# A change to a kernel

A Trainium2 kernel in raw Bass. Each change is traced through the code before it is run; then its result is given, and at the end why.

## The inputs

From the reference program:

~~~python
D_MODEL = 1024
BATCH = 1
SEQ = 512
DEPTH = 2
M_HEADS = 4
M_HEAD_DIM = 256
M_WIDTH = M_HEADS * M_HEAD_DIM
M_CHUNK = 128
CONV_WIDTH = 5
ATT_SLOTS = 8
ATT_HEAD_DIM = 64
ATT_PATTERNS = ((128, 1), (512, 4), (2048, 16))
N_PATTERNS = 3
ATT_HEADS = ATT_SLOTS * N_PATTERNS
ATT_WIDTH = ATT_HEADS * ATT_HEAD_DIM
ATT_OUT = ATT_SLOTS * ATT_HEAD_DIM
D_FF = -(-8 * D_MODEL // (3 * 256)) * 256
DN_ALPHA = (2 * DEPTH) ** 0.25
DN_BETA = (8 * DEPTH) ** -0.25
LN_EPS = 1e-5
NEG = -1e30
IN_SECTIONS = (2 * M_WIDTH, M_WIDTH, M_WIDTH, 4 * M_HEADS, 3 * ATT_WIDTH, 2 * D_MODEL)
N_IN = sum(IN_SECTIONS)
HEAD_DIM = 64
EPS = 1e-6
LRU_WIDTH = D_MODEL // 2
LRU_BLOCKS = 8
LRU_BLOCK = LRU_WIDTH // LRU_BLOCKS
LRU_CONV = 4
LRU_C = 8.0
SB_HEADS = 8
SB_WIDTH = SB_HEADS * HEAD_DIM
Q_BLOCK = 128
N_EVEN_SPLITS = 5
SWA_HEADS = D_MODEL // HEAD_DIM
SWA_KV_HEADS = 4
SWA_GROUP = SWA_HEADS // SWA_KV_HEADS
WINDOW = 128
D_FF_2 = 2816
FFN_CONV = 3
N_EVEN = (DEPTH + 1) // 2
def setup_inputs(seed=0):
    out = dict(first_inputs(seed))
    for name, value in second_inputs(seed + 1).items():
        if name != "x":
            out[name + "_2"] = value
    return out
def setup_inputs(seed=0):
    import zlib
    import numpy as np
    out = dict(_drawn_inputs(seed))
    spreads = {}
    factors = {'conv_w': 5.983,
     'conv_b': 64.0,
     'gn_w': 8.0,
     'b_ada': 5.513,
     'norm_mix_g_2': 8.0,
     'norm_ffn_g_2': 7.621,
     'ev_conv_b_2': 4.595,
     'ev_ba_2': 8.0,
     'ev_bx_2': 8.0,
     'ev_qn_g_2': 8.0,
     'ev_kn_g_2': 21.799,
     'od_qn_g_2': 24.319,
     'od_kn_g_2': 28.196,
     'od_sinks_2': 64.0,
     'ffn_conv_b_2': 8.0}
    for name, (base, spread) in spreads.items():
        noise = np.random.default_rng([zlib.crc32(name.encode()), seed]).standard_normal(out[name].shape)
        drawn = base * np.exp(spread * noise) if base else spread * noise
        out[name] = __import__('jax').numpy.asarray(drawn.astype(out[name].dtype))
    for name, factor in factors.items():
        out[name] = (out[name] * factor).astype(out[name].dtype)
    return out
~~~

## The kernel

This version passes the check below. Parts that the changes do not touch are left out, as marked.

~~~python
from collections import deque
from contextlib import ExitStack
import numpy as np
import concourse.bass as bass
from concourse import mybir
from concourse.alu_op_type import AluOpType as ALU
F32 = mybir.dt.float32
F32R = mybir.dt.float32r
ACT = mybir.ActivationFunctionType
AX = mybir.AxisListType
S = 512
D = 1024
NT = D // 128
FF = 2816
FT = FF // 128
ALPHA = float(4 ** 0.25)
LN_EPS = 1e-5
RMS_EPS = 1e-6
NEG = -1e30
SLOPES = [float(np.float32(2.0) ** np.float32(-8.0 * h / 24)) for h in range(1, 25)]
OFF = [0, 512, 896, 1152, 1280]
NRAW, NSPLIT, AHEAD = 5, 4, 3
CH = 1024
KB = 1024
BASE = 16512
ARENA = BASE + 112 * KB + 256
C_ID, C_ONE, C_TRI, C_ND1, C_ND2, C_GI, C_COL = 0, 128, 256, 384, 512, 640, 672
C_SEL = 680
NCONST = C_SEL + 512
def shape_constants():
# ... lines 31 to 49 left out
    for b in range(4):
        key = 128 * b - 64 + w
        dist = np.abs(p + 64 - w)
        ok = (dist <= 64) & (key >= 0) & (key < S)
        nd0[:, 256 * b:256 * b + 256] = np.where(ok, -1.0 * dist, -1e33)
# ... lines 55 to 69 stand in the diff
    return plan, at
class Null:
    shape = ()
    def __getitem__(self, _):
        return self
    def rearrange(self, *_, **__):
        return self
    def bitcast(self, _):
        return self
    def unsqueeze(self, _):
        return self
    def to_broadcast(self, _):
        return self
class Queues:
# ... lines 84 to 87 left out
    def wait(self, eng, *tokens):
        need = {}
        stack = list(tokens)
        while stack:
            t = stack.pop()
            if t is None:
                continue
            if isinstance(t, list):
                stack += t
            else:
                need[t[0]] = max(need.get(t[0], 0), t[1])
        for s, v in need.items():
            if self.seen[eng].get(s, 0) < v:
                self.seen[eng][s] = v
                self.q[eng].append((s, v, None))
    def op(self, eng, fn, *tokens, sem=None, by=1):
        self.wait(eng, *tokens)
# ... lines 105 to 109 left out
    def now(self):
        return [(e, self.count[e]) for e in ("pe", "act", "dve", "pool") if self.count.get(e)]
class Ring:
    def __init__(self, tiles, tokens=()):
        self.free = deque((t, list(tokens)) for t in tiles)
    def get(self):
        t, w = self.free.popleft()
        return t, w
    def put(self, t, *tokens):
        self.free.append((t, list(tokens)))
def program(nc, A, out, order):
    dry = order is None
    Q = Queues()
# ... lines 123 to 127 left out
    def dma(fn, sem, *w):
        return Q.op("sp", fn, *w, sem=sem, by=16)
    def at(name, kb, shape, dt=F32, base=ARENA):
        if dry:
            return Null()
        n = names[name] = names.get(name, 0) + 1
        return nc.alloc_sbuf_tensor_at(f"{name}_{n}", list(shape), dt, offset=base + int(kb * KB))
    def ring(name, kb, n, width, dt=F32, tokens=(), base=ARENA):
        step = width * 4 / KB
        return Ring([at(f"{name}{i}", kb + i * step, [128, width], dt, base) for i in range(n)], tokens)
# ... lines 138 to 140 left out
    H = at("H", 52, [128, NT, S], F32, BASE)
    UH = at("UH", 68, [128, NT, S], F32R, BASE)
    UL = at("UL", 84, [128, NT, S], F32R, BASE)
    CO = at("CO", 100, [128, NCONST], F32, BASE)
    plan, nvec = vec_plan()
    ngrp = -(-nvec // 128)
# ... lines 147 to 149 left out
    AD = at("AD", cb, [128, 4, 48], F32, BASE)
    cb += 0.75
    SM = at("SM", cb, [128, 160], F32, BASE)
    cb += 0.625
    ST = at("ST", cb, [128, 3, 2, 4, 8], F32, BASE)
    cb += 0.75
    CL = at("CL", cb, [128, 4, 4, 4], F32, BASE)
    cb += 0.25
    EM = at("EM", cb, [128, 2, 4, 4], F32, BASE)
# ... lines 159 to 161 left out
    ident = CO[:, C_ID:C_ID + 128]
# ... lines 163 to 167 left out
    def vec(name, i, j, n=1):
        a = plan[(name, i)][0] + j
        return VT[:, a:a + n]
    PS = Ring([Null()] * 8 if dry else [nc.psum_tensor(f"ps{i}", [128, 512], F32).__enter__() for i in range(8)])
    def mm(o, l, r, start, stop, *w, inc=False, skip=False):
        return pe(lambda e: e.matmul(o, l, r, start=start, stop=stop, skip_group_check=skip), *w, inc=inc)
    def tr(o, i, idn, *w, inc=False):
        return pe(lambda e: e.transpose(o, i, idn), *w, inc=inc)
    def copy(eng, o, i, *w):
        if eng == "act":
            return act(lambda e: e.activation(o, i, ACT.Copy), *w)
        return Q.op(eng, lambda e: e.tensor_copy(o, i), *w)
    def af(o, i, f, *w, **k):
        return act(lambda e: e.activation(o, i, f, **k), *w)
    def tt(o, a, b, op, *w, eng="dve"):
        return Q.op(eng, lambda e: e.tensor_tensor(o, a, b, op), *w)
    def ts(o, a, s1, s2, op0, op1, *w, eng="dve"):
        if s2 is None:
            return Q.op(eng, lambda e: e.tensor_scalar(o, a, s1, None, op0), *w)
        return Q.op(eng, lambda e: e.tensor_scalar(o, a, s1, s2, op0, op1), *w)
    def stt(o, a, s, b, op0, op1, *w):
        return dve(lambda e: e.scalar_tensor_tensor(out=o, in0=a, scalar=s, in1=b, op0=op0, op1=op1), *w)
    def recip(o, i, *w):
        return dve(lambda e: e.reciprocal(o, i), *w)
# ... lines 192 to 198 left out
    def load(i):
        split, name, lay, k0, kn, c0, cw = order[i]
        slot = i % NRAW
        W = A[name][lay]
        src = W[k0 * 128:(k0 + kn) * 128, c0:c0 + cw].rearrange("(t p) n -> p t n", p=128)
        dst = raws[slot][:, 0:kn * cw].rearrange("p (t n) -> p t n", t=kn)
        tok = dma(lambda e: e.dma_start(dst, src), f"w{slot}", raw_free[slot])
# ... lines 206 to 213 left out
        raw, hi, lo = raws[c["slot"]], his[s], los[s]
        t1 = copy("act", hi[:, 0:n], raw[:, 0:n], c["tok"], sp_free[s])
        t2 = tt(lo[:, 0:n], raw[:, 0:n], hi[:, 0:n].bitcast(F32), ALU.subtract, t1, sp_free[s], eng="pool")
        raw_free[c["slot"]] = [t2]
        raw_done.add(i)
        c.update(hi=hi, lo=lo, s=s, w1=[t1], w2=[t2])
    st["nsplit"] = 0
    def pump(i):
        j = st["nsplit"]
        while True:
            while st["load"] < len(order) and (st["load"] < NRAW or (st["load"] - NRAW) in raw_done):
                load(st["load"])
                st["load"] += 1
            if j > min(i + AHEAD, len(order) - 1) or j >= st["load"]:
                break
            if order[j][0]:
                if sp_open[st["split"] % NSPLIT]:
                    break
                splitw(j)
            j += 1
        st["nsplit"] = j
    def weights(spec):
        i = st["get"]
        st["get"] += 1
        if dry:
            used.append(spec)
            return {"i": i, "hi": Null(), "lo": Null(), "raw": Null(), "w1": [], "w2": [], "tok": None}
        assert order[i] == spec
        pump(i)
        c = chunk[i]
        c["i"] = i
        if not spec[0]:
            c["raw"] = raws[c["slot"]]
        else:
            assert "hi" in c
        return c
    def weights_done(c, tok):
        if dry:
            return
        if "s" in c:
            sp_open[c["s"]] = False
            sp_free[c["s"]] = [tok]
        else:
            raw_free[c["slot"]] = [tok]
            raw_done.add(c["i"])
    def mm3(o, wh, wl, xh, xl, first, last, wtok, xtok):
# ... lines 260 to 281 stand in the diff
            c = weights((True, name, lay, k0, 2, c0, 512))
            for kt in range(2):
                k = k0 + kt
                for (cols, m), (bank, bw) in zip(blocks, banks):
                    o = bank[0:m, :]
                    wh, wl = (c[x][:, kt * 512:(kt + 1) * 512] for x in ("hi", "lo"))
# ... lines 288 to 293 left out
    def hilo(hi, lo, src, w, eng="dve"):
        t1 = copy("act", hi, src, w)
        t2 = tt(lo, src, hi.bitcast(F32), ALU.subtract, t1, w, eng=eng)
        return t1, t2
    CS = SM[:, 0:16]
    cs_tok = []
    def ada_units():
        free = []
# ... lines 302 to 308 stand in the diff
                        w, k = c["raw"][:, kt * 512:(kt + 1) * 512], CS[:, cc + k0 + kt:cc + k0 + kt + 1]
                        if k0 + kt == 0:
                            t = ts(ACC[:, :], w, k, None, ALU.mult, None, c["tok"], t)
                        else:
                            t = stt(ACC[:, :], w, k, ACC[:, :], ALU.mult, ALU.add, c["tok"], t)
                    weights_done(c, t)
                    yield
                bank, bw = PS.get()
# ... lines 317 to 323 stand in the diff
                    ad_done.add((blk, q // 4))
                yield
    ad_done = set()
# ... lines 327 to 329 left out
        for _ in range(n):
            if next(fill, 1) == 1:
                break
    def need_ada(blk, part):
        while (blk, part) not in ad_done:
            next(fill)
# ... lines 336 to 354 stand in the diff
            elif name in ("conv_w", "ffn_conv_w_2", "ev_conv_w_2"):
                src = A[name][i].rearrange("a (r p) -> (a r) p", p=128)
            else:
                src = A[name][i].rearrange("(r p) -> r p", p=128)
            r = 0
            while r < nr:
# ... lines 361 to 367 stand in the diff
        bg_tok = dma(lambda e, i=i: e.dma_start(BG[:, i:i + 1], A["b_gates"][i].rearrange("(a b) -> a b", b=1)), "c3")
# ... lines 369 to 384 stand in the diff
    skb_tok = copy("dve", SKB, bank[:, 0:16], tok)
    PS.put(bank, skb_tok)
    C8 = SM[:, 52:56]
    t = stt(C8, vec("ev_lam_2", 0, 0, 4), -1.0, vec("ev_lam_2", 0, 0, 4), ALU.mult, ALU.min, vt_tok)
    t = af(C8, C8, ACT.Exp, t)
    t = af(C8, C8, ACT.Ln, t, bias=1.0)
    LM = SM[:, 56:60]
    t1 = ts(LM, vec("ev_lam_2", 0, 0, 4), -1.0, 0.0, ALU.mult, ALU.max, vt_tok)
    t = tt(C8, C8, LM, ALU.add, t, t1)
    c8_tok = ts(C8, C8, 8.0, None, ALU.mult, None, t)
    QG = SM[:, 60:64]
# ... lines 396 to 422 stand in the diff
    def spread(cols, Dt, lhs, w):
        t = tt(Dt[:, :, :], ident.unsqueeze(1).to_broadcast([128, 4, 128]),
               cols.unsqueeze(2).to_broadcast([128, 4, 128]), ALU.mult, w)
        bank, bw = PS.get()
        tok = mm(bank[:, :], lhs, Dt[:, :, :].rearrange("p a b -> p (a b)"), True, True, t, bw, inc=True)
        return bank, tok
# ... lines 429 to 434 stand in the diff
        sq, R, w0 = norm_tiles()
        pm, tok = mean
        if mod:
            blk, jsc, jsh, part = mod
            ta = [need_ada(blk, p) for p in part]
            ta = ts(S1, ad(blk, jsc), 1.0, None, ALU.add, None, ta, w0)
            tb = tt(B1, S1, b, ALU.mult, ta)
            mt = tt(B1, B1, ad(blk, jsh), ALU.add, tb)
        gt = ts(GB, b, keep, None, ALU.mult, None, w0)
        vb, vw = PS.get()
        for kt in range(NT):
            t = stt(H[:, kt, :], pm[:, :], -1.0 / D, H[:, kt, :], ALU.mult, ALU.add, tok, htok[kt])
            htok[kt] = t
            s, sw = sq.get()
            t = af(s[:, :], H[:, kt, :], ACT.Square, t, sw)
            vt = total(vb, vw, s[:, :], kt, NT, t)
            sq.put(s, vt)
# ... lines 452 to 502 stand in the diff
        while tasks or live:
            if tasks:
                live.append(tasks.popleft())
            live = [g for g in live if next(g, live) is not live]
            step(len(tasks))
    def first_attention(lay, ut):
        w0 = Q.now()
# ... lines 510 to 549 left out
        def head(g, h):
# ... lines 551 to 554 left out
            W = 256 if g == 0 else 128
            V = VA[g % 2]
# ... lines 557 to 629 left out
        L = lins()
# ... lines 631 to 635 left out
        yt = []
        def tail():
            RR = at("RR", 70, [8, 3, 2, S])
            MI = at("MI", 82, [8, 2, S])
# ... lines 640 to 665 left out
            for j in range(4):
# ... lines 667 to 674 left out
                yt.append(list(hilo(YBH[:, j, :], YBL[:, j, :], NUM[:, 0, j, :], [t, w0])))
                yield
        return YBH, YBL, yt, tail()
    def first_mlstm(lay, ut, tail):
# ... lines 679 to 685 stand in the diff
        box = {}
        def gates():
            bank, tok = lin_tile("w_in", lay, 4096, NT, UH, UL, ut)
            t = af(Z16[0:16, :], bank[0:16, :], ACT.Identity, tok, bg_tok, w0, bias=BG[:, lay:lay + 1])
            PS.put(bank, t)
            for j in range(4):
                t1 = dma(lambda e, j=j: e.dma_start(G4[:, j, :], Z16[4 * j:4 * j + 4, :]), "c5", t, w0)
            box["g"] = t1
            yield
        def lins():
# ... lines 696 to 705 left out
            for h in range(4):
                made[h] = []
                for i, f0 in enumerate((2 * h, 2 * h + 1, 8 + 2 * h, 9 + 2 * h)):
# ... lines 709 to 717 left out
                    t = ts(q[:, :], pad[:, 0:512], vec("conv_w", lay, f0, 1), vec("conv_b", lay, f0, 1),
                           ALU.mult, ALU.add, t, qw)
                    for k in range(1, 5):
                        t = stt(q[:, :], pad[:, k:k + 512], vec("conv_w", lay, 16 * k + f0, 1), q[:, :],
                                ALU.mult, ALU.add, t)
# ... lines 723 to 764 stand in the diff
        PD = [at("PF", 32, [128, 1280]), at("PB", 37, [128, 1280])]
# ... lines 766 to 775 stand in the diff
        def head(h):
            while len(made.get(h, ())) < 4:
                next(L, None)
            qk = made[h]
            nt_ = []
            for d in range(2):
                bank, bw = PS.get()
                tok = mm(bank[:, :], CO[0:4, h:h + 1].to_broadcast([4, 128]), NR[:, d, :], True, True,
                         nt, bw, inc=True)
                t = copy("act", NA[d][:, :], bank[:, :], tok, rel["NA"])
                PS.put(bank, t)
                nt_.append(t)
            ptk = [[], []]
            pd_free = rel["PD"]
            for sb in range(4):
                bank, bw = PS.get()
# ... lines 792 to 794 left out
                for d in range(2):
                    c0, c1 = (sb * 128, 512) if d == 0 else (0, sb * 128 + 128)
# ... lines 797 to 853 left out
            for v in range(2):
                b0, t0 = nb[(0, v)]
                b1, t1 = nb[(1, v)]
                x, xw = xr_.get()
                ta = tt(HV[v][:, :], b0[:, :], NB[0][:, :], ALU.mult, t0, nt_, rel["HV"])
                tb_ = tt(x[:, :], b1[:, :], NB[1][:, :], ALU.mult, t1, nt_, xw)
                PS.put(b0, ta)
                PS.put(b1, tb_)
# ... lines 862 to 887 stand in the diff
                if h:
                    next(tasks[h - 1], None)
                if h < 4:
# ... lines 891 to 896 left out
    def first_block(lay, ut, htok):
        YBH, YBL, ybt, tail = first_attention(lay, ut)
        YA, yat = first_mlstm(lay, ut, tail)
        w0 = Q.now()
        YAH, YAL = at("YAH", 32, [128, NT, S], F32R), at("YAL", 48, [128, NT, S], F32R)
        SH, SL = at("SH", 16, [128, NT, S], F32R), at("SL", 64, [128, NT, S], F32R)
        sg = ring("sg", 80, 6, 512, tokens=w0)
        yt = []
# ... lines 905 to 913 left out
        w1 = Q.now()
        stk = []
        for m in range(NT):
# ... lines 917 to 928 left out
                r.append((s, t))
            t = tt(r[0][0][:, :], r[0][0][:, :], r[1][0][:, :], ALU.add, r[0][1], r[1][1])
            sg.put(r[1][0], t)
# ... lines 932 to 938 stand in the diff
        sg = ring("fg", 88, 3, 520, tokens=w0)
# ... lines 940 to 946 stand in the diff
                t = copy("act", s[:, 2:514], bank[:, :], tok, sw)
                PS.put(bank, t)
                x, xw = sg.get()
                t = ts(x[:, 0:512], s[:, 0:512], vec("ffn_conv_w_2", lay, m, 1), vec("ffn_conv_b_2", lay, m, 1),
                       ALU.mult, ALU.add, t, z, xw)
                for k in (1, 2):
                    t = stt(x[:, 0:512], s[:, k:k + 512], vec("ffn_conv_w_2", lay, 22 * k + m, 1), x[:, 0:512],
                            ALU.mult, ALU.add, t)
                sg.put(s, t)
                s = x
                t = af(s[:, 0:512], s[:, 0:512], ACT.Silu, t)
# ... lines 958 to 970 stand in the diff
        for t_, (x, xt) in enumerate(zip(tiles, toks)):
            s, sw = tmp.get()
            t = af(s[:, 0:512], x, ACT.Square, xt, sw)
            tok = mm(bank[0:8, :], CO[:, C_GI + 8 * t_:C_GI + 8 * t_ + 8], s[:, 0:512], t_ == 0, t_ == n - 1,
                     t, bw, inc=True)
# ... lines 976 to 989 left out
    def even_layer(ut, htok):
        w0 = Q.now()
        YH, YL = at("YH", 0, [128, NT, S], F32R), at("YL", 16, [128, NT, S], F32R)
        XR, GR = at("XR", 32, [128, 4, S]), at("GR", 40, [128, 4, S])
        QK = at("QK", 48, [128, 8, S])
        V = at("V", 64, [128, 4, 512])
        BD = at("BD", 72, [128, 2, 4, 128])
        RG = [at(f"RG{i}", 76 + 2 * i, [8, S]) for i in range(2)]
# ... lines 998 to 1000 left out
        for a, wn in enumerate(("ev_wa_2", "ev_wx_2")):
            for par in range(2):
                src = A[wn][0].rearrange("(t x) k j -> x k t j", x=2)[par]
                bd_tok = dma(lambda e, a=a, par=par, src=src: e.dma_start(
                    BD[64 * par:64 * par + 64, a, :, 64 * par:64 * par + 64], src), "c6", t)
        yt = [None] * 8
# ... lines 1007 to 1014 stand in the diff
                qt.append(t)
            G = lin_rows("ev_w_in_2", 0, 2048, [(slice(128 * b, 128 * b + 128), 128) for b in range(4)], UH, UL, ut)
            next(G)
# ... lines 1018 to 1029 left out
                bank, tok = lin_tile("ev_w_in_2", 0, 128 * i, NT, UH, UL, ut)
# ... lines 1031 to 1041 left out
                bank, tok = lin_tile("ev_w_in_2", 0, 512 + 128 * i, NT, UH, UL, ut)
# ... lines 1043 to 1075 left out
        L, R = lins(), lru()
        while next(L, L) is not L:
            next(R, None)
        for _ in R:
            pass
        nq, nk = nqk
        w1 = Q.now()
        zr = Ring([at(f"zs{i}", (32, 37, 42, 72)[i], [128, 1280]) for i in range(4)], w1)
        spr = Ring([at(f"sp{i}", 77 + 5 * i, [128, 1280]) for i in range(3)], w1)
        box = {}
# ... lines 1086 to 1136 left out
        for h in range(8):
            if h < 7:
                next(hs[h + 1])
            next(hs[h])
            if h < 6:
# ... lines 1142 to 1148 stand in the diff
        QT = at("QT", 32, [128, NT, S])
        KT_ = at("KT", 48, [128, 2, 640])
        V = at("OV", 53, [128, 4, 256])
# ... lines 1152 to 1154 left out
        pts = ring("op", 83, 2, 1024, tokens=w0)
        RG = at("ORG", 91, [8, S])
        tmp = ring("otmp", 93, 1, 512, tokens=w0)
# ... lines 1158 to 1166 stand in the diff
                kt.append([t, z])
            kn = head_norm([KT_[:, i, 128:640] for i in range(2)], kt, QG[:, 3:4], tmp, RG, 4, w0)
            next(kn)
            cs = [weights((True, "od_w_in_2", 0, 4 * i, 4, 1280, 256)) for i in range(2)]
# ... lines 1171 to 1196 left out
                    bank, tok = lin_tile("od_w_in_2", 0, 128 * i, NT, UH, UL, ut)
# ... lines 1198 to 1222 left out
        def head(h):
# ... lines 1224 to 1241 left out
            t = ts(mx, mx, SKB[:, h:h + 1], -1.0, ALU.max, ALU.mult, t, skb_tok)
            t0 = af(ex, mx, ACT.Exp, t, wm, bias=SKB[:, h:h + 1])
            for b in range(4):
# ... lines 1245 to 1251 stand in the diff
            for b in range(4):
# ... lines 1253 to 1258 stand in the diff
                bank, bw = PS.get()
                lo_ = 1 if half == 0 else 0
                for n in range(lo_, 4):
                    c0 = 512 * half + 128 * n
# ... lines 1263 to 1272 left out
            for b in range(4):
                for n in range(2):
                    if b == 0 and n == 0:
                        continue
                    last = mm(pv[po:po + 64, b * 128:(b + 1) * 128], V[:, b - 1 + n, kv * 64:(kv + 1) * 64],
                              p[:, 256 * b + 128 * n:256 * b + 128 * n + 128], n == 0 or b == 0, n == 1,
                              et, vt, pw, inc=b == 3 and n == 1)
            pts.put(p, last)
            if x:
                u = hilo(YH[:, i, :], YL[:, i, :], pv[:, :], [last, w0])
                PS.put(pv, *u)
# ... lines 1284 to 1290 stand in the diff
    ta = ts(S1, ad(0, 1), 1.0, None, ALU.add, None, ta)
    ut, htok = [], []
    for kt in range(NT):
        bank, bw = PS.get()
        for b in range(4):
            tok = tr(bank[:, b * 128:(b + 1) * 128], X0[:, b, kt * 128:(kt + 1) * 128], ident, xn_tok, bw, inc=b == 3)
        s, sw = sq.get()
        t1 = ts(s[:, :], bank[:, :], S1[:, kt:kt + 1], ad(0, 0, kt, 1), ALU.mult, ALU.add, tok, ta, sw)
# ... lines 1299 to 1304 left out
    for lay in range(2):
        mean = first_block(lay, ut, htok)
        ut = norm_ln(htok, mean, vec("ln1_g", lay, 0, 8), vec("ln1_b", lay, 0, 8), ALPHA, (lay, 4, 3, (1, 2)))
        mean = ffn(lay, ut, htok, lay, False)
# ... lines 1309 to 1320 stand in the diff
        tt_ = []
        for half in range(2):
            bank, bw = PS.get()
            for i in range(4):
                kt = 4 * half + i
                tok = tr(bank[:, i * 128:(i + 1) * 128], H[:, kt, b * 128:(b + 1) * 128], ident, htok[kt], bw,
                         inc=i == 3)
# ... lines 1328 to 1331 left out
    Q.wait("sp", done)
# ... lines 1333 to 1336 left out
def emit(nc, Q):
    with ExitStack() as ctx:
        sems = {s: ctx.enter_context(nc.semaphore(f"s_{s}")) for s in Q.count}
# ... lines 1340 to 1374 left out
    arrays, A = {}, {}
# ... lines 1376 to 1379 left out
        A[name] = nc.dram_tensor(f"in_{name}", a.shape, _mybir.dt.from_np(a.dtype), kind="ExternalInput").ap()
# ... lines 1381 to 1385 left out
~~~

## The check

Each version is built for the chip and then run in the instruction-level simulator with its race detector on. The run must end, and the outputs must be finite and agree with the reference within bounds. A version can fail by a data race, a semaphore race, a deadlock, NaN or inf, wrong values, a read of memory that it has not written, or a refusal by the build. The simulator fills memory that was never written with NaN and refuses most reads of bytes that still belong to an earlier tile. The race detector takes semaphore waits and drains, with what follows from them, as order. Queue order serves between TensorE's matmuls and transposes, except in the row-tile case below; on another engine it does not order a compute instruction's write after an earlier compute instruction's read, whatever the distance. It also counts as data races, when nothing orders them, two engines on one PSUM bank and 32-partition quadrant, reads included; two matmuls from different row tiles of one tiling mode into one bank and quadrant; and two Pool instructions in which different Q7 cores both read or both write the same 16 partitions, the cores being counted from each operand's start partition. A wait on an engine's compute instruction covers its earlier compute instructions. Most reads of SBUF or PSUM bytes last written under another tensor's name are refused, padding included.

## Change 1, to the kernel above

~~~diff
--- before.py
+++ after.py
@@ -55,15 +55,17 @@
         ok = (w > p) & (w <= p + 128) & ((w >= 128) | (b > 0))
         swa[:, 256 * b:256 * b + 256] = np.where(ok, 0.0, NEG)
     return c, nd0, swa
-VECS = [("b_ada", 48, 2), ("conv_w", 80, 2), ("conv_b", 16, 2), ("gn_w", 8, 2),
+VECS = [("c", 8, 1), ("c_2", 8, 1), ("b_ada", 48, 2), ("conv_w", 80, 2), ("conv_b", 16, 2), ("gn_w", 8, 2),
         ("ln1_g", 8, 2), ("ln1_b", 8, 2), ("ln2_g", 8, 2), ("ln2_b", 8, 2),
-        ("c", 8, 1), ("c_2", 8, 1), ("ada_b_2", 48, 2), ("norm_mix_g_2", 8, 2),
+        ("ada_b_2", 48, 2), ("norm_mix_g_2", 8, 2),
         ("norm_ffn_g_2", 8, 2), ("ev_conv_w_2", 16, 1), ("ev_conv_b_2", 4, 1), ("ev_ba_2", 4, 1),
         ("ev_bx_2", 4, 1), ("ev_lam_2", 4, 1), ("ffn_conv_w_2", 66, 2), ("ffn_conv_b_2", 22, 2),
         ("ev_qn_g_2", 1, 1), ("ev_kn_g_2", 1, 1), ("od_qn_g_2", 1, 1), ("od_kn_g_2", 1, 1)]
 def vec_plan():
     at, plan = 0, {}
     for name, rows, n in VECS:
+        if name == "conv_w":
+            at = 128
         for i in range(n):
             plan[(name, i)] = (at, rows)
             at += rows
@@ -260,22 +262,25 @@
         mm(o, wh, xh, first, False, wtok[0], xtok)
         mm(o, wh, xl, False, False)
         return mm(o, wl, xh, False, last, wtok[1], inc=last)
-    def lin_tile(name, lay, c0, KT, XH, XL, xtok):
+    def lin_tiles(tiles, KT, XH, XL, xtok):
         filler(1)
-        bank, bw = PS.get()
+        banks = [PS.get() for _ in tiles]
+        toks = [None] * len(tiles)
         for k0 in range(0, KT, 8):
             kn = min(8, KT - k0)
-            c = weights((True, name, lay, k0, kn, c0, 128))
-            Q.wait("pe", bw)
+            cs = [weights((True, name, lay, k0, kn, c0, 128)) for name, lay, c0 in tiles]
             for kt in range(kn):
                 k = k0 + kt
-                last = kt == kn - 1
-                mm(bank[:, :], c["hi"][:, kt * 128:(kt + 1) * 128], XH[:, k, :], k == 0, False, c["w1"], xtok[k])
-                mm(bank[:, :], c["hi"][:, kt * 128:(kt + 1) * 128], XL[:, k, :], False, False)
-                tok = mm(bank[:, :], c["lo"][:, kt * 128:(kt + 1) * 128], XH[:, k, :], False, k == KT - 1,
-                         c["w2"], inc=last)
-            weights_done(c, tok)
-        return bank, tok
+                for i, (c, (bank, bw)) in enumerate(zip(cs, banks)):
+                    wh, wl = (c[x][:, kt * 128:(kt + 1) * 128] for x in ("hi", "lo"))
+                    mm(bank[:, :], wh, XH[:, k, :], k == 0, False, c["w1"], xtok[k][0], bw)
+                    mm(bank[:, :], wl, XH[:, k, :], False, False, c["w2"])
+                    toks[i] = mm(bank[:, :], wh, XL[:, k, :], False, k == KT - 1, xtok[k][1], inc=kt == kn - 1)
+            for c, tok in zip(cs, toks):
+                weights_done(c, tok)
+        return [(bank, tok) for (bank, _), tok in zip(banks, toks)]
+    def lin_tile(name, lay, c0, KT, XH, XL, xtok):
+        return lin_tiles([(name, lay, c0)], KT, XH, XL, xtok)[0]
     def lin_rows(name, lay, c0, blocks, XH, XL, xtok):
         banks = [PS.get() for _ in blocks]
         for k0 in range(0, NT, 2):
@@ -302,7 +307,7 @@
         for blk, (wn, cc) in enumerate((("w_ada", 0), ("w_ada", 0), ("ada_w_2", 8), ("ada_w_2", 8))):
             bn = "b_ada" if blk < 2 else "ada_b_2"
             for q in range(12):
-                t = [vt_tok, cs_tok, free]
+                t = [vt0_tok, cs_tok, free]
                 for k0 in range(0, 8, 2):
                     c = weights((False, wn, blk % 2, k0, 2, 512 * q, 512))
                     for kt in range(2):
@@ -317,7 +322,8 @@
                 for m in range(4):
                     tok = mm(bank[:, m:m + 1], ACC[:, m * 128:(m + 1) * 128], onec, True, True, t, bw, inc=m == 3)
                 free = [tok]
-                t = tt(AD[:, blk, 4 * q:4 * q + 4], bank[:, 0:4], vec(bn, blk % 2, 4 * q, 4), ALU.add, tok, vt_tok)
+                t = tt(AD[:, blk, 4 * q:4 * q + 4], bank[:, 0:4], vec(bn, blk % 2, 4 * q, 4), ALU.add, tok,
+                       vt0_tok if blk < 2 else vt_tok)
                 PS.put(bank, t)
                 ad_tok[(blk, q // 4)] = t
                 if q % 4 == 3:
@@ -336,19 +342,24 @@
         return ad_tok[(blk, part)]
     def ad(blk, j, t=0, n=8):
         return AD[:, blk, 8 * j + t:8 * j + t + n]
-    c_tok = dma(lambda e: e.dma_start(CO[:, :], A["const"]), "c0")
     rows = at("rows", 0, [128, ngrp, 128])
     z_tok = pool(lambda e: e.memset(rows[:, :, :], 0.0))
     X0 = at("X0", 8, [128, 4, D])
-    x_tok = dma(lambda e: e.dma_start(X0[:, :, :], A["x"][0].rearrange("(b p) d -> p b d", p=128)), "c1")
-    v_tok = None
+    v_tok, v0_tok = None, None
     for name, nr, n in VECS:
+        if name == "conv_w":
+            v0_tok = v_tok
+            c_tok = dma(lambda e: e.dma_start(CO[:, :], A["const"]), "c0")
+            x_tok = dma(lambda e: e.dma_start(X0[:, :, :], A["x"][0].rearrange("(b p) d -> p b d", p=128)), "c1")
+            if not dry:
+                pump(-AHEAD - 1)
+        vs = "c2" if v0_tok else "c9"
         for i in range(n):
             a, _ = plan[(name, i)]
             if nr == 1:
                 for x in range(2):
                     v_tok = dma(lambda e, a=a, x=x, name=name: e.dma_start(
-                        rows[a % 128:a % 128 + 1, a // 128, 64 * x:64 * x + 64], A[name]), "c2", z_tok)
+                        rows[a % 128:a % 128 + 1, a // 128, 64 * x:64 * x + 64], A[name]), vs, z_tok)
                 continue
             if name in ("c", "c_2", "ev_ba_2", "ev_bx_2", "ev_lam_2"):
                 src = A[name].rearrange("a (r p) -> (a r) p", p=128)
@@ -361,7 +372,7 @@
                 g, q = divmod(a + r, 128)
                 m = min(nr - r, 128 - q)
                 v_tok = dma(lambda e, g=g, q=q, m=m, r=r, src=src: e.dma_start(
-                    rows[q:q + m, g, :], src[r:r + m, :]), "c2", z_tok)
+                    rows[q:q + m, g, :], src[r:r + m, :]), vs, z_tok)
                 r += m
     BG = SM[0:16, 16:18]
     for i in range(2):
@@ -369,16 +380,41 @@
     SK = SM[0:1, 20:36]
     sk_tok = dma(lambda e: e.dma_start(SK, A["od_sinks_2"]), "c3")
     vt_tok = []
-    for g0 in range(0, ngrp, 4):
+    S1, B1, GB = (SM[:, 64 + 8 * i:72 + 8 * i] for i in range(3))
+    EPS_LN, EPS_RMS, WARM = SM[:, 104:105], SM[:, 105:106], SM[:, 106:107]
+    DN = SM[:, 120:128]
+    def turn(g0, n, w):
         bank, bw = PS.get()
-        n = min(4, ngrp - g0)
         for g in range(n):
-            tok = tr(bank[:, g * 128:(g + 1) * 128], rows[:, g0 + g, :], ident, c_tok, v_tok, bw, inc=g == n - 1)
+            tok = tr(bank[:, g * 128:(g + 1) * 128], rows[:, g0 + g, :], ident, c_tok, w, bw, inc=g == n - 1)
         t = copy("dve", VT[:, g0 * 128:(g0 + n) * 128], bank[:, 0:n * 128], tok)
         PS.put(bank, t)
-        vt_tok.append(t)
+        return t
+    def first_norm():
+        ncol = SM[:, 128:136]
+        sqt = at("sqt", 24, [128, D])
+        lt = []
+        for b in range(4):
+            xb = X0[:, b, :]
+            m = ncol[:, b:b + 1]
+            t = dve(lambda e, m=m, xb=xb: e.tensor_reduce(m, xb, AX.X, ALU.add), x_tok)
+            t = ts(m, m, 1.0 / D, None, ALU.mult, None, t)
+            t = ts(xb, xb, m, None, ALU.subtract, None, t)
+            v = ncol[:, 4 + b:5 + b]
+            t = af(sqt[:, :], xb, ACT.Square, t, lt, accum_out=v)
+            lt = [t]
+            t = ts(v, v, 1.0 / D, LN_EPS, ALU.mult, ALU.add, t)
+            t = af(v, v, ACT.Sqrt, t)
+            t = recip(v, v, t)
+            t = ts(xb, xb, v, None, ALU.mult, None, t)
+        return t
+    vt0_tok = turn(0, 1, v0_tok)
     for i, cn in enumerate(("c", "c_2")):
-        cs_tok.append(af(CS[:, 8 * i:8 * i + 8], vec(cn, 0, 0, 8), ACT.Silu, vt_tok))
+        cs_tok.append(af(CS[:, 8 * i:8 * i + 8], vec(cn, 0, 0, 8), ACT.Silu, vt0_tok))
+    eps_tok = [dve(lambda e: e.memset(EPS_LN, LN_EPS)), dve(lambda e: e.memset(EPS_RMS, RMS_EPS))]
+    xn_tok = first_norm()
+    for g0 in range(1, ngrp, 4):
+        vt_tok.append(turn(g0, min(4, ngrp - g0), v_tok))
     SKB = SM[:, 36:52]
     bank, bw = PS.get()
     tok = mm(bank[:, 0:16], CO[0:1, C_ONE:C_ONE + 128], SK, True, True, sk_tok, c_tok, bw, inc=True)
@@ -396,27 +432,6 @@
     t = None
     for i, (vn, sc) in enumerate((("ev_qn_g_2", 0.125), ("ev_kn_g_2", 1.0), ("od_qn_g_2", 0.125), ("od_kn_g_2", 1.0))):
         qg_tok = ts(QG[:, i:i + 1], vec(vn, 0, 0, 1), sc, None, ALU.mult, None, vt_tok)
-    S1, B1, MC, RC, GB = (SM[:, 64 + 8 * i:72 + 8 * i] for i in range(5))
-    EPS_LN, EPS_RMS = SM[:, 104:105], SM[:, 105:106]
-    eps_tok = [dve(lambda e: e.memset(EPS_LN, LN_EPS)), dve(lambda e: e.memset(EPS_RMS, RMS_EPS))]
-    MM_, EX, DN = SM[:, 112:116], SM[:, 116:120], SM[:, 120:128]
-    ncol = SM[:, 128:136]
-    sqt = at("sqt", 24, [128, D])
-    lt = []
-    for b in range(4):
-        xb = X0[:, b, :]
-        m = ncol[:, b:b + 1]
-        t = dve(lambda e, m=m, xb=xb: e.tensor_reduce(m, xb, AX.X, ALU.add), x_tok)
-        t = ts(m, m, 1.0 / D, None, ALU.mult, None, t)
-        t = ts(xb, xb, m, None, ALU.subtract, None, t)
-        v = ncol[:, 4 + b:5 + b]
-        t = af(sqt[:, :], xb, ACT.Square, t, lt, accum_out=v)
-        lt = [t]
-        t = ts(v, v, 1.0 / D, LN_EPS, ALU.mult, ALU.add, t)
-        t = af(v, v, ACT.Sqrt, t)
-        t = recip(v, v, t)
-        t = ts(xb, xb, v, None, ALU.mult, None, t)
-    xn_tok = t
     def norm_tiles():
         w = Q.now()
         return ring("nrm", 88, 2, 512, tokens=w), at("nrd", 92, [128, S]), w
@@ -429,6 +444,10 @@
     def rstd(dst, src, scale, eps, w):
         t = af(dst, src, ACT.Sqrt, w, eps_tok, scale=scale, bias=eps)
         return recip(dst, dst, t)
+    def warm():
+        wt = box_sqrt.get("t")
+        box_sqrt["t"] = af(WARM, EPS_LN, ACT.Sqrt, eps_tok, wt)
+    box_sqrt = {}
     def total(bank, bw, x, i, n, *w):
         return mm(bank[:, :], ones, x, i == 0, i == n - 1, *w, bw, inc=True)
     def norm_ln(htok, mean, g, b, keep, mod):
@@ -452,51 +471,79 @@
         PS.put(pm, htok[-1])
         tok = rstd(R[:, :], vb[:, :], 1.0 / D, EPS_LN, [vt, w0])
         PS.put(vb, tok)
-        ut = []
+        if not mod:
+            warm()
+            sb, sbw = PS.get()
+            for kt in range(NT):
+                t = stt(H[:, kt, :], H[:, kt, :], g[:, kt:kt + 1], R[:, :], ALU.mult, ALU.mult, tok, htok[kt])
+                t = ts(H[:, kt, :], H[:, kt, :], keep, GB[:, kt:kt + 1], ALU.mult, ALU.add, t, gt)
+                htok[kt] = [t]
+                s, sw = sq.get()
+                t = af(s[:, :], H[:, kt, :], ACT.Square, t, sw)
+                vt = total(sb, sbw, s[:, :], kt, NT, t)
+                sq.put(s, vt)
+            return sb, vt
+        ut = split_tiles(sq, lambda kt, s, sw: ts(
+            s, H[:, kt, :], S1[:, kt:kt + 1], B1[:, kt:kt + 1], ALU.mult, ALU.add,
+            first(kt, stt(H[:, kt, :], H[:, kt, :], g[:, kt:kt + 1], R[:, :], ALU.mult, ALU.mult, tok, htok[kt])),
+            mt, sw))
         for kt in range(NT):
-            t = stt(H[:, kt, :], H[:, kt, :], g[:, kt:kt + 1], R[:, :], ALU.mult, ALU.mult, tok, htok[kt])
-            if mod:
+            htok[kt] = [af(H[:, kt, :], H[:, kt, :], ACT.Identity, ut[kt][0], gt, scale=keep, bias=GB[:, kt:kt + 1])]
+        return ut
+    def first(kt, tok):
+        return tok
+    def split_tiles(sq, make):
+        ut, back = [], None
+        for kt in range(NT + 1):
+            if kt < NT:
                 s, sw = sq.get()
-                t1 = ts(s[:, :], H[:, kt, :], S1[:, kt:kt + 1], B1[:, kt:kt + 1], ALU.mult, ALU.add, t, mt, sw)
-                u = list(hilo(UH[:, kt, :], UL[:, kt, :], s[:, :], t1))
-                sq.put(s, *u)
-                ut.append(u)
-            htok[kt] = [af(H[:, kt, :], H[:, kt, :], ACT.Identity, t, gt, ut[-1:] and ut[-1],
-                           scale=keep, bias=GB[:, kt:kt + 1])]
+                t1 = make(kt, s[:, :], sw)
+                hi = copy("act", UH[:, kt, :], s[:, :], t1)
+            if back:
+                k, r, h = back
+                lo = tt(UL[:, k, :], r[:, :], UH[:, k, :].bitcast(F32), ALU.subtract, h)
+                sq.put(r, lo)
+                ut.append([h, lo])
+            back = (kt, s, hi)
         return ut
-    def norm_rms(htok, g, mod):
+    def norm_rms(htok, squares, g, mod):
         sq, R, w0 = norm_tiles()
         blk, jsc, jsh, part = mod
         ta = [need_ada(blk, p) for p in part]
         ta = ts(S1, ad(blk, jsc), 1.0, None, ALU.add, None, ta, w0)
         mt = tt(S1, S1, g, ALU.mult, ta)
-        vb, vw = PS.get()
-        for kt in range(NT):
-            s, sw = sq.get()
-            t = af(s[:, :], H[:, kt, :], ACT.Square, htok[kt], sw)
-            vt = total(vb, vw, s[:, :], kt, NT, t)
-            sq.put(s, vt)
+        vb, vt = squares
         tok = rstd(R[:, :], vb[:, :], 1.0 / D, EPS_RMS, [vt, w0])
         PS.put(vb, tok)
-        ut = []
-        for kt in range(NT):
-            s, sw = sq.get()
-            t = tt(s[:, :], H[:, kt, :], R[:, :], ALU.mult, tok, sw, htok[kt])
-            t1 = ts(s[:, :], s[:, :], S1[:, kt:kt + 1], ad(blk, jsh, kt, 1), ALU.mult, ALU.add, t, mt)
-            u = list(hilo(UH[:, kt, :], UL[:, kt, :], s[:, :], t1))
-            sq.put(s, *u)
-            ut.append(u)
-        return ut
-    def residual(name, lay, KT, XH, XL, xtok, htok, gate, means=False):
-        pm, pw = PS.get() if means else (None, None)
+        def make(kt, s, sw):
+            t = tt(s, H[:, kt, :], R[:, :], ALU.mult, tok, sw, htok[kt])
+            return ts(s, s, S1[:, kt:kt + 1], ad(blk, jsh, kt, 1), ALU.mult, ALU.add, t, mt)
+        return split_tiles(sq, make)
+    def residual(name, lay, KT, XH, XL, xtok, htok, gate, sums):
+        warm()
+        if sums == "squares":
+            sq = ring("rsq", 88, 2, 512, tokens=Q.now())
+        pm, pw = PS.get() if sums else (None, None)
+        tok = None
+        def add(m):
+            if sums == "means":
+                return total(pm, pw, H[:, m, :], m, NT, htok[m])
+            s, t = held.pop()
+            r = total(pm, pw, s[:, :], m, NT, t)
+            sq.put(s, r)
+            return r
+        held = []
         for m in range(NT):
             bank, tok = lin_tile(name, lay, m * 128, KT, XH, XL, xtok)
+            if sums and m:
+                add(m - 1)
             t = stt(H[:, m, :], bank[:, :], gate[:, m:m + 1], H[:, m, :], ALU.mult, ALU.add, tok, htok[m])
             PS.put(bank, t)
             htok[m] = [t]
-            if means and m:
-                total(pm, pw, H[:, m - 1, :], m - 1, NT, htok[m - 1])
-        return (pm, total(pm, pw, H[:, NT - 1, :], NT - 1, NT, htok[NT - 1])) if means else None
+            if sums == "squares":
+                s, sw = sq.get()
+                held.append((s, af(s[:, :], H[:, m, :], ACT.Square, t, sw)))
+        return (pm, add(NT - 1)) if sums else None
     def roll(tasks, step):
         live = []
         tasks = deque(tasks)
@@ -679,7 +726,10 @@
         w0 = Q.now()
         VM = at("VM", 46, [128, 4, D])
         G4 = at("G4", 62, [4, 4, S])
-        Z16 = at("Z16", 90.25, [128, S])
+        Z16 = at("Z16", 40, [128, S])
+        ONE = at("ONE", 42, [4, S])
+        RT = at("RT", 86.25, [4, 4, S])
+        NR = at("NR", 86.125, [4, 2, S])
         qk_tiles = [at(f"mq{i}", 70 + 2 * i, [128, S]) for i in range(6)]
         vm_tok = []
         made = {}
@@ -723,42 +773,49 @@
                     padr.put(pad, t)
                     t = af(q[:, :], q[:, :], ACT.Silu, t)
                     made[h].append((q, t))
+        def scan(o, a, b, init, op0, op1, *w):
+            return dve(lambda e: e.tensor_tensor_scan(o, a, b, init, op0, op1), *w)
+        def gate_rows():
+            o_t = dve(lambda e: e.memset(ONE[:, :], 1.0), w0)
+            F4 = G4[:, 1:4:2, :]
+            t = stt(RT[:, 0:2, :], F4, -1.0, F4, ALU.mult, ALU.min, box["g"], w0)
+            t = af(RT[:, 0:2, :], RT[:, 0:2, :], ACT.Exp, t)
+            t = af(RT[:, 0:2, :], RT[:, 0:2, :], ACT.Ln, t, bias=1.0)
+            yield
+            t = stt(RT[:, 2:4, :], F4, 0.0, RT[:, 0:2, :], ALU.min, ALU.subtract, t)
+            rev = [slice(0, S), slice(S - 1, None, -1)]
+            fs = [scan(RT[:, d, rev[d]], ONE[:, :], RT[:, 2 + d, rev[d]], 0.0, ALU.mult, ALU.add, t, o_t)
+                  for d in range(2)]
+            yield
+            at_ = [tt(G4[:, 2 * d, :], G4[:, 2 * d, :], RT[:, d, :], ALU.subtract, fs) for d in range(2)]
+            mt = [scan(G4[:, 1 + 2 * d, rev[d]], ONE[:, :], G4[:, 2 * d, rev[d]], NEG, ALU.mult, ALU.max, at_)
+                  for d in range(2)]
+            yield
+            et = stt(RT[:, 0:2, :], RT[:, 0:2, :], -1.0, F4, ALU.mult, ALU.subtract, mt)
+            yield
+            bank, bw = PS.get()
+            for r in range(4):
+                src = (G4[:, 0, :], G4[:, 2, :], RT[:, 0, :], RT[:, 1, :])[r]
+                for b in range(4):
+                    tok = tr(bank[:, 16 * r + 4 * b:16 * r + 4 * b + 4], src[:, b * 128:(b + 1) * 128],
+                             CO[0:4, 0:4], et, at_, bw, inc=b == 3)
+            t = copy("dve", CL[:, :, :, :].rearrange("p a b c -> p (a b c)"), bank[:, 0:64], tok, w0)
+            PS.put(bank, t)
+            box["cl"] = t
+            box["nt"] = ts(NR[:, :, :], F4, -1.0, None, ALU.mult, None, mt, tok)
+            box["em"] = af(EM[:, :, :, :], CL[:, 2:4, :, :], ACT.Exp, t, w0)
         L = lins()
         for _ in gates():
             pass
+        GR_ = gate_rows()
         for _ in tail:
             next(L, None)
+            next(GR_, None)
+        for _ in GR_:
+            pass
         w1 = Q.now()
         YA = at("YA", 16, [128, NT, S])
-        RT = at("RT", 32, [4, 4, S])
-        ONE = at("ONE", 42, [4, S])
-        NR = at("NR", 86.125, [4, 2, S])
         box.update(qk=Ring(qk_tiles, w1), pad=ring("pad", 82, 1, 520, tokens=w1), w=w1)
-        o_t = dve(lambda e: e.memset(ONE[:, :], 1.0), w1)
-        F4 = G4[:, 1:4:2, :]
-        t = stt(RT[:, 0:2, :], F4, -1.0, F4, ALU.mult, ALU.min, box["g"], w1)
-        t = af(RT[:, 0:2, :], RT[:, 0:2, :], ACT.Exp, t)
-        t = af(RT[:, 0:2, :], RT[:, 0:2, :], ACT.Ln, t, bias=1.0)
-        t = stt(RT[:, 2:4, :], F4, 0.0, RT[:, 0:2, :], ALU.min, ALU.subtract, t)
-        def scan(o, a, b, init, op0, op1, *w):
-            return dve(lambda e: e.tensor_tensor_scan(o, a, b, init, op0, op1), *w)
-        rev = [slice(0, S), slice(S - 1, None, -1)]
-        fs = [scan(RT[:, d, rev[d]], ONE[:, :], RT[:, 2 + d, rev[d]], 0.0, ALU.mult, ALU.add, t, o_t)
-              for d in range(2)]
-        at_ = [tt(G4[:, 2 * d, :], G4[:, 2 * d, :], RT[:, d, :], ALU.subtract, fs) for d in range(2)]
-        mt = [scan(G4[:, 1 + 2 * d, rev[d]], ONE[:, :], G4[:, 2 * d, rev[d]], NEG, ALU.mult, ALU.max, at_)
-              for d in range(2)]
-        nt = ts(NR[:, :, :], F4, -1.0, None, ALU.mult, None, mt, w1)
-        et = stt(RT[:, 0:2, :], RT[:, 0:2, :], -1.0, F4, ALU.mult, ALU.subtract, mt)
-        bank, bw = PS.get()
-        for r in range(4):
-            src = (G4[:, 0, :], G4[:, 2, :], RT[:, 0, :], RT[:, 1, :])[r]
-            for b in range(4):
-                tok = tr(bank[:, 16 * r + 4 * b:16 * r + 4 * b + 4], src[:, b * 128:(b + 1) * 128],
-                         CO[0:4, 0:4], et, at_, bw, inc=b == 3)
-        t = copy("dve", CL[:, :, :, :].rearrange("p a b c -> p (a b c)"), bank[:, 0:64], tok, w1)
-        PS.put(bank, t)
-        em = af(EM[:, :, :, :], CL[:, 2:4, :, :], ACT.Exp, t, w1)
         while "v" not in box:
             next(L, None)
         w2 = Q.now()
@@ -766,10 +823,10 @@
         xr_ = ring("xr", 42, 2, 512, tokens=w2)
         HV = [at(f"HV{i}", 62 + 2 * i, [128, S]) for i in range(2)]
         DT = at("DT", 66, [128, 4, 128])
-        SQ = at("SQ", 66, [128, S])
         NB = [at("NB0", 84.125, [128, S]), at("NB1", 68, [128, S])]
+        SQ = [at("SQ", 66, [128, S]), NB[1]]
         NA = [at(f"NA{i}", 90.25 + 2 * i, [128, S]) for i in range(2)]
-        cl_t = t
+        nt, cl_t, em = box["nt"], box["cl"], box["em"]
         ya_tok = []
         BO = [0, 128, 384, 768]
         rel = {k: w2 for k in ("NA", "PD", "DN", "DT", "NB", "HV")}
@@ -862,26 +919,29 @@
                 t = tt(HV[v][:, :], HV[v][:, :], x[:, :], ALU.add, ta, tb_)
                 xr_.put(x, t)
                 hv.append(t)
+            yield
             pm, bw = PS.get()
             for v in range(2):
                 tok = total(pm, bw, HV[v][:, :], v, 2, hv[v])
+            sqs = []
+            for v in range(2):
+                t = stt(HV[v][:, :], pm[:, :], -1.0 / 256, HV[v][:, :], ALU.mult, ALU.add, tok)
+                sqs.append(af(SQ[v][:, :], HV[v][:, :], ACT.Square, t, tk, hv))
+                hv[v] = t
+            PS.put(pm, hv[1])
             yield
             bank, bw = PS.get()
             for v in range(2):
-                t = stt(HV[v][:, :], pm[:, :], -1.0 / 256, HV[v][:, :], ALU.mult, ALU.add, tok)
-                hv[v] = t
-                t = af(SQ[:, :], HV[v][:, :], ACT.Square, t, bank_t if v else tk)
-                bank_t = total(bank, bw, SQ[:, :], v, 2, t)
+                bank_t = total(bank, bw, SQ[v][:, :], v, 2, sqs[v])
             rel["DT"] = [bank_t]
-            PS.put(pm, hv[1])
-            yield
             t = rstd(NB[0][:, :], bank[:, :], 1.0 / 256, EPS_LN, [bank_t, hv])
             PS.put(bank, t)
             for v in range(2):
                 t2 = stt(YA[:, 2 * h + v, :], HV[v][:, :], vec("gn_w", lay, 2 * h + v, 1), NB[0][:, :],
                          ALU.mult, ALU.mult, t, w1)
                 ya_tok.append(t2)
-            rel["NB"] = rel["HV"] = [t2]
+            rel["HV"] = [t2]
+            rel["NB"] = [t2, bank_t]
         tasks = [head(h) for h in range(4)]
         for h in range(5):
             for _ in range(4):
@@ -932,7 +992,7 @@
             u = hilo(SH[:, m, :], SL[:, m, :], r[0][0][:, :], [t, w1])
             sg.put(r[0][0], *u)
             stk.append(list(u))
-        return residual("w_out", lay, NT, SH, SL, stk, htok, ad(lay, 2), True)
+        return residual("w_out", lay, NT, SH, SL, stk, htok, ad(lay, 2), "means")
     def ffn(lay, ut, htok, blk, conv):
         w0 = Q.now()
         GH, GL = at("GH", 0, [128, FT, S], F32R), at("GL", 44, [128, FT, S], F32R)
@@ -940,7 +1000,10 @@
         n1, n2, n3 = ("ffn_w_gate_2", "ffn_w_up_2", "ffn_w_down_2") if conv else ("w1", "w3", "w2")
         gt = []
         for m in range(FT):
-            bank, tok = lin_tile(n1, lay, 128 * m, NT, UH, UL, ut)
+            if m == 0:
+                (bank, tok), ahead = lin_tiles([(n1, lay, 0), (n2, lay, 0)], NT, UH, UL, ut)
+            else:
+                bank, tok = lin_tile(n1, lay, 128 * m, NT, UH, UL, ut)
             s, sw = sg.get()
             if conv:
                 z = pool(lambda e, s=s: e.memset(s[:, 0:2], 0.0), sw)
@@ -958,13 +1021,14 @@
             else:
                 t = af(s[:, 0:512], bank[:, :], ACT.Silu, tok, sw)
                 PS.put(bank, t)
-            bank, tok = lin_tile(n2, lay, 128 * m, NT, UH, UL, ut)
+            bank, tok = lin_tile(n2, lay, 128 * m, NT, UH, UL, ut) if m else ahead
             t = tt(s[:, 0:512], s[:, 0:512], bank[:, :], ALU.mult, t, tok)
             PS.put(bank, t)
             u = hilo(GH[:, m, :], GL[:, m, :], s[:, 0:512], [t, w0])
             sg.put(s, *u)
             gt.append(list(u))
-        return residual(n3, lay, FT, GH, GL, gt, htok, ad(blk, 5), not conv)
+        return residual(n3, lay, FT, GH, GL, gt, htok, ad(blk, 5),
+                        (None if lay else "squares") if conv else "means")
     def head_norm(tiles, toks, gcol, tmp, RG, sel_n, wr):
         bank, bw = PS.get()
         n = len(tiles)
@@ -1007,8 +1071,9 @@
         vt, nqk = [], []
         def lins():
             qt = []
+            two = lin_tiles([("ev_w_in_2", 0, 1024), ("ev_w_in_2", 0, 1152)], NT, UH, UL, ut)
             for i in range(8):
-                bank, tok = lin_tile("ev_w_in_2", 0, 1024 + 128 * i, NT, UH, UL, ut)
+                bank, tok = two[i] if i < 2 else lin_tile("ev_w_in_2", 0, 1024 + 128 * i, NT, UH, UL, ut)
                 yield
                 t = copy("act", QK[:, i, :], bank[:, :], tok, w0)
                 PS.put(bank, t)
@@ -1142,7 +1207,7 @@
                 next(hs[h + 2])
             next(hs[h], None)
             filler(2)
-        residual("ev_w_out_2", 0, NT, YH, YL, yt, htok, ad(2, 2))
+        return residual("ev_w_out_2", 0, NT, YH, YL, yt, htok, ad(2, 2), "squares")
     def odd_layer(ut, htok):
         w0 = Q.now()
         YH, YL = at("OYH", 0, [128, NT, S], F32R), at("OYL", 16, [128, NT, S], F32R)
@@ -1158,9 +1223,8 @@
         mk_tok = dma(lambda e: e.dma_start(MK[:, :], A["swa"]), "c7", w0)
         kt, vt, qt, kd, yt = [], [], {}, [], []
         def lins():
-            for i in range(2):
-                bank, tok = lin_tile("od_w_in_2", 0, 1024 + 128 * i, NT, UH, UL, ut)
-                yield
+            two = lin_tiles([("od_w_in_2", 0, 1024), ("od_w_in_2", 0, 1152)], NT, UH, UL, ut)
+            for i, (bank, tok) in enumerate(two):
                 z = pool(lambda e, i=i: e.memset(KT_[:, i, 0:128], 0.0), w0)
                 t = copy("act", KT_[:, i, 128:640], bank[:, :], tok, w0)
                 PS.put(bank, t)
@@ -1245,7 +1309,6 @@
                 te = af(sc[:, b * 256:(b + 1) * 256], sc[:, b * 256:(b + 1) * 256], ACT.Exp, t,
                         bias=mx[:, b:b + 1], accum_out=dn[:, b:b + 1])
             yield
-            yield
             t = tt(dn, dn, ex, ALU.add, te, t0)
             t = recip(dn, dn, t)
             tn = []
@@ -1253,6 +1316,7 @@
                 tn.append(ts(sc[:, b * 256:(b + 1) * 256], sc[:, b * 256:(b + 1) * 256], dn[:, b:b + 1], None,
                              ALU.mult, None, t))
             small.put(sm, tn)
+            yield
             p, ptw = pts.get()
             et = []
             for half in range(2):
@@ -1284,7 +1348,7 @@
                 yt.append(list(u))
         L = lins()
         roll([head(h) for h in range(16)], lambda left: next(L, None) if left % 2 == 0 else filler(1))
-        residual("od_w_out_2", 0, NT, YH, YL, yt, htok, ad(3, 2))
+        return residual("od_w_out_2", 0, NT, YH, YL, yt, htok, ad(3, 2), "squares")
     w0 = Q.now()
     sq, _, _ = norm_tiles()
     ta = [need_ada(0, 0)]
@@ -1309,12 +1373,12 @@
         if lay == 0:
             ut = norm_ln(htok, mean, vec("ln2_g", 0, 0, 8), vec("ln2_b", 0, 0, 8), ALPHA, (1, 1, 0, (0,)))
         else:
-            norm_ln(htok, mean, vec("ln2_g", 1, 0, 8), vec("ln2_b", 1, 0, 8), 1.0, None)
+            squares = norm_ln(htok, mean, vec("ln2_g", 1, 0, 8), vec("ln2_b", 1, 0, 8), 1.0, None)
     for lay in range(2):
-        ut = norm_rms(htok, vec("norm_mix_g_2", lay, 0, 8), (2 + lay, 1, 0, (0, 1)))
-        (even_layer, odd_layer)[lay](ut, htok)
-        ut = norm_rms(htok, vec("norm_ffn_g_2", lay, 0, 8), (2 + lay, 4, 3, (1, 2)))
-        ffn(lay, ut, htok, 2 + lay, True)
+        ut = norm_rms(htok, squares, vec("norm_mix_g_2", lay, 0, 8), (2 + lay, 1, 0, (0, 1)))
+        squares = (even_layer, odd_layer)[lay](ut, htok)
+        ut = norm_rms(htok, squares, vec("norm_ffn_g_2", lay, 0, 8), (2 + lay, 4, 3, (1, 2)))
+        squares = ffn(lay, ut, htok, 2 + lay, True)
     w0 = Q.now()
     OT = at("OT", 0, [128, 4, D])
     for b in range(4):
~~~

### Trace

1. Hunks in order.
- `VECS`/`vec_plan`: `c` and `c_2` move to the front, ahead of `b_ada`, and `conv_w` is forced to row 128.
- `lin_tiles`: several PSUM banks and weight chunks at once; the order becomes hi·XH, lo·XH, hi·XL; waits split into `xtok[k][0]` and `[1]`.
- `ada_units`: waits on `vt0_tok`.
- Setup DMAs: new semaphore `c9`, `CO` and `X0` loads moved, early `pump(-AHEAD - 1)`.
- `turn`, `first_norm`, SM columns: `GB` moves to 80:88, `WARM` is 106, and `MC`, `RC`, `MM_`, `EX` go.
- `warm`, `norm_ln`, `split_tiles`, `norm_rms`, `residual`: tiles `rsq` and `nrm`, and a held sum bank.
- `first_mlstm`: Z16, ONE, RT and NR placement; `gate_rows` interleaved with the attention tail; `SQ[1]` is `NB[1]`; a yield moves.
- ffn, even and odd layers: paired lin tiles, return values, one yield moved and one removed.

2. Vector table. `c` is 0..7, `c_2` 8..15, `b_ada` 16..111. The remaining rows total 724-16-96 = 612, so they run 128..739. Then `ngrp` = 6, as for 724 before. `turn(0,1)`, `turn(1,4)` and `turn(5,1)` cover groups 0..5. Rows 112..127 are read by the transpose and hold the memset zeros. Both `b_ada` copies lie in group 0, whose DMAs all increment `c9`; `v0_tok` is the full `c9` count, and nothing increments it later. `c2` likewise is waited at its last value. No ambiguity remains.

3. Could a later reader of VT rely on the `vt_tok` wait removed from blocks 0 and 1? `conv_w` is read on DVE, and VT is written on DVE, where the Trainium skill (VectorE: DVE Perf Modes) says a same-engine read after write needs a semaphore. `t = stt(C8, ..., vt_tok)` still makes DVE wait for every group before any layer. ACT gets the same through `af(C8, C8, ACT.Exp, t)`. Closed. Blocks 2 and 3 keep `vt_tok`.

4. `pump(-4)`: loads run while `st["load"] < NRAW`, giving slots 0..4. Then j = 0 > min(-1, ...) breaks with no split. Later pumps continue from 5 loads. `c_tok` and `x_tok` are issued before `turn` and `first_norm` use them.

5. `lin_tiles` with two tiles, chunks i and i+1. `pump(i)` splits at most to i+3. `pump(i+1)` may try i+4; where i to i+4 are all split chunks, its slot equals that of i and `sp_open` breaks there. i+1 has its own split slot, so `assert "hi" in c` holds. Load i+1 needs i-4 in `raw_done`, which is already consumed. Each tile has its own bank, `start` is true only at k = 0, and stop falls on the third product of k = KT-1. The last matmul of the chunk increments, and MATMULs complete in program order, so `sp_free = [tok]` covers all reads. For KT = 22, kn is 8, 8, 6.

6. `xtok[k][0]` must be a hi token and `[1]` the lo token. `split_tiles` appends `[h, lo]`; `stk`, `gt`, odd `yt` and the attention `yt` are lists from `hilo`. The even `yt` entries and the first `ut` are filled in left-out lines, so their form is not printed.

7. `split_tiles` with two tiles a and b. kt = 0 takes a; kt = 1 takes b, then lo of 0 frees a; kt = 2 takes a; kt = 8 only flushes 7. The lo waits `h`, which waited `t1`, so the write of a is seen, and the ACT read of a precedes the put. UL's old PE readers precede through `htok` or the sum bank. In `norm_ln`, `af(H...)` waits `ut[kt][0]`, the ACT copy that waited for the DVE read of H. Closed.

8. Without `mod`, `stt` then `ts(..., keep, GB)` gives H·g·R + b with keep 1, the old value. Squares go into bank `sb`, which `norm_rms` consumes and puts back after the reciprocal. Values and arguments agree: ffn of layer 1 returns None and no norm follows it.

9. `residual` with "squares": `rsq` is 88..92 KB, over `fg` 88..94.1 KB. Its tokens are `Q.now()` taken after all `fg` uses are issued. m = 0 takes a; m = 1 runs `add(0)`, puts a and takes b; at m = 7 `add(6)` comes first, and `add(7)` follows the loop. `held` never exceeds one. Could the ACT square race the next `stt` on H? Square, total, `rstd`, split, lin tile, `tok` is a waited chain. Closed. `WARM` has no reader, and its writes are chained by `wt`.

10. `first_mlstm` places RT at 86.25..94.25 KB and NR at 86.125..90.125 KB, so they overlap. Is RT clobbered? NR is written by `ts(NR, F4, ..., mt, tok)`, where `tok` is the last transpose, which follows `et` and every RT read. After that nothing reads RT; heads read NR under its own name. NA at 90.25 over RT's end waits `w2`. Top is 94.25 KB, the end NA already had.

11. Do these tiles meet the tail's? RR is 70..82 and MI 82..86, G4 62..70, VM 46..62; Z16 40..42 and ONE 42..44 miss them. NUM and any other tail tile are in left-out lines. PB 37..42 later covers Z16, which a DMA read: `Q.now()` omits DMA, but DVE waited `box["g"]` first, so `w2` carries it.

12. In `gate_rows`, the scans overwrite G4 rows 1 and 3 only after `at_`, which follows `fs`, which waited the last raw F4 read. `et` waits `mt`. The bank is taken and put inside one segment. CL and EM wait `w0`, which covers layer 0's heads. The loop `for _ in GR_` guarantees `box["nt"]`, `["cl"]`, `["em"]`.

13. `SQ[1]` is `NB[1]`. Its reader `tb_` precedes HV's add, which `hv` and `tok` carry before the Square. PE reads it before `bank_t`, and `rel["NB"] = [t2, bank_t]` holds the next writer. `rel["DT"]` is now set one segment later, together with `rel["NB"]`. The visible yield count is unchanged; the segment in which the next head reads `rel["DT"]` is left out.

14. Odd head: `small.put(sm, tn)` still follows the normalisation. The moved yield keeps the count. `lins` stays a generator and merely advances faster. The even pair holds two banks over one yield. In ffn m = 0, `ahead` is read once and put. Bank use grows by one or two of eight where few others are held.

15. Weighing. No fault follows from a printed line. The riskiest new access is NR over RT, closed by the `mt, tok` wait; next are the tail's unseen tiles beside RT and the later release of DT. The forecast is that it passes, with the remaining doubt on a race or overlap in those unseen places.

Verdict before the run: it passes the check (chance of passing: 76 in 100).

### Result

The version passed the check.

## Why change 1 passed

A near version failed with a data race:

~~~text
RaceCondition: Single-core race (core 0)
WRITE(NB1_1_117) without proper synchronization with prior op READ(G4_1_95) which is PE instruction #1857, but this WRITE is only synchronized with PE instructions through #1855.
Prior Instruction I-2358 :  PE Matmult wait:S[s_act]>=309 out=[dt.float32@ps6_set:[[512, 128], [1, 512]]] in=[dt.float32@G4_1_95_set+1536:[[2048, 4], [1, 512]], dt.float32@CO_1_65_set+1:[[1192, 4], [0, 128]]] start_tensor_calc=True stop_tensor_calc=True tile_size=(32, 128) tile_position=(0, 0)  update:S[s_pe]++1
[cut]
~~~

From that version to this one:

~~~diff
--- before.py
+++ after.py
@@ -730,4 +730,5 @@
         ONE = at("ONE", 42, [4, S])
         RT = at("RT", 86.25, [4, 4, S])
+        NR = at("NR", 86.125, [4, 2, S])
         qk_tiles = [at(f"mq{i}", 70 + 2 * i, [128, S]) for i in range(6)]
         vm_tok = []
@@ -790,5 +791,4 @@
             mt = [scan(G4[:, 1 + 2 * d, rev[d]], ONE[:, :], G4[:, 2 * d, rev[d]], NEG, ALU.mult, ALU.max, at_)
                   for d in range(2)]
-            box["nt"] = mt
             yield
             et = stt(RT[:, 0:2, :], RT[:, 0:2, :], -1.0, F4, ALU.mult, ALU.subtract, mt)
@@ -803,4 +803,5 @@
             PS.put(bank, t)
             box["cl"] = t
+            box["nt"] = ts(NR[:, :, :], F4, -1.0, None, ALU.mult, None, mt, tok)
             box["em"] = af(EM[:, :, :, :], CL[:, 2:4, :, :], ACT.Exp, t, w0)
         L = lins()
@@ -837,7 +838,7 @@
             for d in range(2):
                 bank, bw = PS.get()
-                tok = mm(bank[:, :], CO[0:4, h:h + 1].to_broadcast([4, 128]), G4[:, 1 + 2 * d, :], True, True,
+                tok = mm(bank[:, :], CO[0:4, h:h + 1].to_broadcast([4, 128]), NR[:, d, :], True, True,
                          nt, bw, inc=True)
-                t = af(NA[d][:, :], bank[:, :], ACT.Copy, tok, rel["NA"], scale=-1.0)
+                t = copy("act", NA[d][:, :], bank[:, :], tok, rel["NA"])
                 PS.put(bank, t)
                 nt_.append(t)
~~~

In the passing version, the head matmuls take their row from `NR[:, d, :]`, not from G4. G4 lies at 62 to 70 KB. The head tiles cover all of it: `HV` at 62 and 64, `DT` at 66, and `NB[1]` at 68. The line that keeps this right is `box["nt"] = ts(NR[:, :, :], F4, -1.0, None, ALU.mult, None, mt, tok)`. It copies the negated G4 rows to 86.125 to 90.125 KB, between `NB0` and `NA`. Its `tok` also puts the write after the transposes that read RT, which NR overlaps. The head tiles' first writes wait on `w2`, which covers this copy.

The near version set `box["nt"] = mt`, and every head read `G4[:, 1 + 2 * d, :]`. The message shows the d = 1 read: offset +1536 elements is 6 KB, so G4 row 3 at 68 KB, exactly `NB[1]`. The operand `CO_1_65_set+1` makes it h = 1. The write to NB1 had waited PE only through #1855, while the read was #1857. That write is likely head 0's, since its issuing line is left out. The deciding rule comes from the check and the message: a write needs a wait that covers the earlier read by another engine. Ordering alone would not have rescued later heads, because the tiles overwrite G4 (not run).

On a chip. No chip run of this version is shown, and a pass in the simulator leaves that open.

The trace in hindsight. The forecast was right. Step 10 decided it: it placed NR over RT, closed that overlap by `mt, tok`, and noted that heads read NR. It did not ask why the copy is needed. G4's 62 to 70 KB appears in step 11, but is compared only with the attention tail's tiles and not with `HV`, `DT` and `NB[1]`, where the near version failed. Steps 6, 11 and 13 rested on left-out lines: the form of the even `yt`, the tail's unseen tiles beside RT, and the later release of `rel["DT"]`. The pass settles all three for this check.

To carry over. When a change alters which tile per-head matmuls read, compare that tile's byte range with every tile the heads write, since a head may still read after an earlier head has begun writing. If they overlap, check for a copy placed outside those tiles and ordered after the last reader of the bytes it takes.
